# A change to a kernel

A Trainium2 kernel in raw Bass. Each change is traced through the code before it is run; then its result is given, and at the end why.

## The inputs

From the reference program:

~~~python
D_MODEL = 1024
BATCH = 1
SEQ = 256
DEPTH = 2
GRID_W = 64
CTX_LEN = 256
MIX_WIDTH = D_MODEL
RWKV_WIDTH = MIX_WIDTH // 2
CONV_WIDTH = MIX_WIDTH - RWKV_WIDTH
HEAD_SIZE = 64
RWKV_HEADS = RWKV_WIDTH // HEAD_SIZE
DECAY_LORA = 64
ICLR_LORA = 64
GATE_LORA = 128
CONV_K = 3
D_FF = 7 * D_MODEL // 2
N_EXPERTS = 8
TOP_K = 2
N_DENSE = (DEPTH + 1) // 2
N_MOE = DEPTH // 2
DN_ALPHA = (2 * DEPTH) ** 0.25
DN_BETA = (8 * DEPTH) ** -0.25
LN_EPS = 1e-5
GN_EPS = 64e-5
NORM_EPS = 1e-12
PROJ_SIZES = (RWKV_WIDTH, RWKV_WIDTH, RWKV_WIDTH, 2 * DECAY_LORA, 2 * ICLR_LORA, GATE_LORA, CONV_WIDTH, CONV_WIDTH, CONV_WIDTH)
PROJ_COLS = sum(PROJ_SIZES)
SPLIT_IDX = tuple(sum(PROJ_SIZES[:i + 1]) for i in range(len(PROJ_SIZES) - 1))
VALUE_GROUPS = (2, 8)
kernel_name = "hybrid_rwkv7_shortconv_moe_deepnorm_dit"
~~~

The reference program's inputs, by name, type and shape:

~~~text
x: float32 [1, 256, 1024]
c: float32 [1, 1024]
ctx: float32 [1, 256, 1024]
c_ctx: float32 [1024]
w_mod: float32 [2, 1024, 6144]
b_mod: float32 [2, 6144]
w_in: float32 [2, 1024, 3456]
rk_w0: float32 [2, 2, 512]
rk_w2: float32 [2, 2, 64, 512]
rk_a0: float32 [2, 2, 512]
rk_a2: float32 [2, 2, 64, 512]
rk_kk: float32 [2, 512]
rk_ka: float32 [2, 512]
rk_rk: float32 [2, 8, 64]
rk_g2: float32 [2, 128, 512]
rk_lnx_g: float32 [2, 512]
rk_lnx_b: float32 [2, 512]
conv_w: float32 [2, 3, 512]
w_out: float32 [2, 1024, 1024]
ln1_g: float32 [2, 1024]
ln1_b: float32 [2, 1024]
ln2_g: float32 [2, 1024]
ln2_b: float32 [2, 1024]
ffn_w1: float32 [1, 1024, 3584]
ffn_w3: float32 [1, 1024, 3584]
ffn_w2: float32 [1, 3584, 1024]
router_w: float32 [1, 1024, 8]
router_b: float32 [1, 8]
moe_w1: float32 [1, 8, 1024, 3584]
moe_w3: float32 [1, 8, 1024, 3584]
moe_w2: float32 [1, 8, 3584, 1024]
~~~

## The kernel

This version passes the check below. Parts that the changes do not touch are left out, as marked.

~~~python
import concourse.bass as bass
from concourse import mybir
from contextlib import ExitStack
def hybrid_kernel(nc, x, c, ctx, c_ctx, w_mod, b_mod, w_in, rk_w0, rk_w2, rk_a0, rk_a2, rk_kk, rk_ka, rk_rk, rk_g2,
                  rk_lnx_g, rk_lnx_b, conv_w, w_out, ln1_g, ln1_b, ln2_g, ln2_b, ffn_w1, ffn_w3, ffn_w2,
                  router_w, router_b, moe_w1, moe_w3, moe_w2, out):
    fp32 = mybir.dt.float32
    i32 = mybir.dt.int32
    f32r = mybir.dt.float32r
    ALU = mybir.AluOpType
    ACT = mybir.ActivationFunctionType
    AX = mybir.AxisListType
    P = 128
    L = w_mod.shape[0]
    D = x.shape[2]
    KD = D // P
    TC, TL = ctx.shape[1], x.shape[1]
    T = TC + TL
# ... lines 19 to 22 left out
    NT = T // P
    GRID = 64
    FF = ffn_w1.shape[2]
    NE = moe_w1.shape[1]
    DECAY = 0.6065306597126334
    ALPHA = float((2 * L) ** 0.25)
    LN_EPS, GN_EPS = 1e-5, 64e-5
    RING = 4
    UNIT = 2048
    MRING = 7
    MUNIT = 4096
# ... lines 34 to 39 stand in the diff
            return es.enter_context(nc.sbuf_tensor(name, shape, dt))
        sems = {}
        def sem(name):
            if name not in sems:
                sems[name] = es.enter_context(nc.semaphore(name))
            return sems[name]
        def wait(eng, name, value):
            if isinstance(value, int) and value <= 0:
# ... lines 48 to 54 stand in the diff
        keep = sb("keep", [P, 3, P])
        ident, heads, ones_t = keep[:, 0, :], keep[:, 1, :], keep[:, 2, :]
        tri_c = sb("tri_c", [P, 4, HS])
        above = sb("above", [P, P])
        ident_c = sb("ident_c", [P, HS])
        level_c = sb("level_c", [P, 2, 6, HS])
# ... lines 61 to 72 left out
        at = 0
# ... lines 74 to 82 left out
        o_hb = o_x + 2 * NP * NT * (P + 1)
        o_mix = o_hb + KD * T
        o_ring = o_mix + KD * T
# ... lines 86 to 92 left out
        def area(off, *dims):
            n = 1
            for d in dims:
                n *= d
            assert off + n <= SIZE, (off, n)
            v = arena[:, off:off + n]
            if len(dims) == 1:
                return v
            names = "abcdef"[:len(dims)]
            return v.rearrange(f"p ({' '.join(names)}) -> p {' '.join(names)}", **dict(zip(names, dims)))
# ... lines 103 to 105 left out
        X = area(o_x, KD, T)
        HB = area(o_hb, KD, T)
# ... lines 108 to 114 left out
        R = area(o, NP, T)
        K = area(o + 2048, NP, T)
        VTK = area(o_hb, NT, NP, P)
        RATE1 = area(o_hb + 2048, NP, T)
        V = area(o + 4096, NP, T)
# ... lines 120 to 159 left out
        HT = area(o_ln, 2, T)
# ... lines 161 to 166 left out
        ps = es.enter_context(nc.psum_tensor("bank", [P, 8, 512], fp32))
        bank = [ps[:, i, :] for i in range(8)]
        def pk(b, *dims):
            names = "abcdef"[:len(dims)]
            n = 1
            for d in dims:
                n *= d
            return bank[b][:, 0:n].rearrange(f"p ({' '.join(names)}) -> p {' '.join(names)}", **dict(zip(names, dims)))
# ... lines 175 to 183 left out
        def acc_unit(m, k):
            l, part = m // 3, m % 3
# ... lines 186 to 194 left out
        for l in range(L):
# ... lines 196 to 211 left out
            if l % 2 == 0:
# ... lines 213 to 222 left out
                for j, (nm, _, g) in enumerate(names):
# ... lines 224 to 227 left out
                    part, k = divmod(j - 1, 12)
# ... lines 229 to 240 left out
        def wait_split(eng, key):
            eng.wait_ge(sem("w_lo"), split_of[key] + 1)
        def split_hi(act, i):
            if i >= len(splits):
                return
            key = splits[i][0]
            wait_unit(act, key)
            if i >= 2:
                wait(act, *splits[i - 2][1])
            act.activation(split_views(key)[0], slot_view(key), ACT.Copy).then_inc(sem("w_hi"), 1)
        def split_lo(pool, i):
            hi, lo = split_views(splits[i][0])
            pool.wait_ge(sem("w_hi"), i + 1)
            pool.tensor_tensor(lo, slot_view(splits[i][0]), hi, ALU.subtract).then_inc(sem("w_lo"), 1)
# ... lines 255 to 257 left out
        def three(out_, pairs, first=True, last=True):
# ... lines 259 to 264 left out
        def wait_unit(eng, key):
            i = index[key]
            wait(eng, f"slot{i % RING}", 16 * (i // RING + 1))
# ... lines 268 to 273 left out
        def blk(i):
            return slice(32 * i, 32 * i + 32)
# ... lines 276 to 289 left out
                    updates[l_, st_, i_] = un
        UTOT = [updates[l_, 7, 3] for l_ in range(L)]
        def CTOK(l, ct):
            both = l < L - 1 or NP <= ct < 3 * NP + 2
            return slice(0, T) if both else slice(TC, T)
        def LTOK(l):
# ... lines 296 to 302 stand in the diff
        o_m = o_ring + 14 * UNIT
        table_at = [o_m + 5888]
        def table(*dims):
            n = 1
            for d in dims:
                n *= d
            v = area(table_at[0], *dims)
            table_at[0] += n
            return v
        logit = table(2, NE)
        top_v = table(2, 8)
        top_i = table(2, 8).bitcast(mybir.dt.uint32)
        top_f = table(2, 8)
        one_hot = table(2, 2, NE)
        gw = table(4, 2)
        chosen = table(2, NE)
        rank = table(2, NE)
        slot_f = table(4)
# ... lines 321 to 330 stand in the diff
        GSM = area(o_m, 768)
        SGM = area(o_m + 768, 768)
        GT = area(o_m + 1536, 6, P)
        YS = area(o_m + 2304, 768)
        XG = area(o_m + 3072, KD, SLOTS)
# ... lines 336 to 341 stand in the diff
            return MUNIT // (D if kind == "w2" else CHUNKS[s][1])
        def units_of(kind, s):
            n = (CHUNKS[s][1] if kind == "w2" else D) // P // unit_rows((kind, s, 0))
            return [(kind, s, part) for part in range(n)]
        order = []
        for s in range(NC):
            order += units_of("w1", s) + units_of("w3", s)
            if s:
                order += units_of("w2", s - 1)
        order += units_of("w2", NC - 1)
        NU = len(order)
        assert NU % MRING == 0
# ... lines 354 to 359 stand in the diff
                return [(ps[:, b:b + 2, :].rearrange("p b n -> p (b n)")[:, 0:768], slice(0, 768))]
            return [(bank[b][:, 0:n // 2], slice(0, n // 2)), (bank[b + 1][:, 0:n // 4], slice(n // 2, n // 2 + n // 4))]
# ... lines 362 to 390 stand in the diff
                e1_ = sp.value_load(it_i[0:1, bass.ds(i + 1, 1)], min_val=0, max_val=NE - 1)
                for j in range(MRING):
                    load(e1_, i + 1, j)
# ... lines 394 to 401 stand in the diff
                eng.dma_start(y[0:NS_A, 512 * h:512 * h + 512], YS[NS_A * h:NS_A * h + NS_A, 0:512]) \
                   .then_inc(sem("m_yo"), 16)
            for q in narrow:
                eng.dma_start(y[NS_A:SLOTS, 256 * q:256 * q + 256], YS[blk(q), 512:768]).then_inc(sem("m_yo"), 16)
        def moe_pool(pool):
# ... lines 407 to 409 left out
            for n in range(2):
                for t in range(2):
                    at = bass.IndirectOffsetOnAxis(ap=slot_i[:, 2 * n + t:2 * n + t + 1], axis=0)
                    nc.gpsimd.indirect_dma_start(slot_x, at, XTK[:, t], None).then_inc(sem("slot_x"), 16)
            pool.wait_ge(sem("slot_y"), 1)
            for t in range(2):
                for n in range(2):
                    at = bass.IndirectOffsetOnAxis(ap=slot_i[:, 2 * n + t:2 * n + t + 1], axis=0)
                    nc.gpsimd.indirect_dma_start(YG[:, n, t], None, slot_y, at).then_inc(sem(f"tok_y{t}"), 16)
        def moe_act(act, ln_act):
            for t in range(2):
                for h in range(2):
                    act.wait_ge(sem("xtkT"), 2 * t + h + 1)
                    act.activation(XTK[:, t, 512 * h:512 * h + 512], bank[1 + h][:], ACT.Copy).then_inc(sem("xtk"), 1)
            act.wait_ge(sem("gate_d"), 1)
            act.activation(gw[:, 1, :], gw[:, 0, :], ACT.Exp).then_inc(sem("gate_e"), 1)
            def rows(i):
                act.dma_start(XR, slot_x.rearrange("(i s) d -> i s d", s=SLOTS)[bass.ds(i, 1)][0]).then_inc(sem("m_xr"), 16)
            def gather(i):
                for r in range(2):
                    act.wait_ge(sem("m_ga"), 2 * i + r + 1)
                    act.activation(XG[:, 4 * r:4 * r + 4, :], pk(r, 4, SLOTS), ACT.Copy).then_inc(sem("m_xg"), 1)
            def gate_rows(i, s):
# ... lines 433 to 438 stand in the diff
                    act.wait_ge(sem("m_g"), NC * i + s + 1)
                    for src, cols in spans(0, s):
                        ins = act.activation(SGM[:, cols], src, ACT.Sigmoid)
                    ins.then_inc(sem("m_sig"), 1)
                    if s:
# ... lines 444 to 467 stand in the diff
                for h in range(2):
                    n = 2 * t + h
                    act.wait_ge(sem("outT"), n + 1)
                    ins = act.activation(OUTT[:, t, 512 * h:512 * h + 512], bank[n][:], ACT.Copy)
            ins.then_inc(sem("fin"), 1)
        def moe_dve(dve, ln_dve, modulate, link):
            modulate(1, 3, 3, 4, (1,), ("ln_x", 2 * KD), False)
            tt, ts = nc.vector.tensor_tensor, nc.vector.tensor_scalar
            dve.wait_ge(sem("iota"), 1)
            link(nc.vector.tensor_copy(io, io_i))
            dve.sem_inc(sem("m_s"), 1)
            dve.sem_inc(sem("m_g"), 1)
            dve.sem_inc(sem("m_gt"), 1)
            dve.wait_ge(sem("router_mm"), 1)
            dve.wait_ge(sem("router_load"), 32)
            link(tt(logit, pk(0, 2, NE), rb[:, None, :].to_broadcast([P, 2, NE]), ALU.add))
            for t in range(2):
                link(nc.vector.max(top_v[:, t], logit[:, t]))
                link(nc.vector.max_index(top_i[:, t], top_v[:, t], logit[:, t]))
            link(nc.vector.tensor_copy(top_f, top_i))
            tt(gw[:, 0, :], top_v[:, :, 1], top_v[:, :, 0], ALU.subtract).then_inc(sem("gate_d"), 1)
            for n in range(2):
                for t in range(2):
                    link(ts(one_hot[:, n, t], io[:, 0:NE], top_f[:, t, n:n + 1], None, ALU.is_equal))
            tt(chosen, one_hot[:, 0], one_hot[:, 1], ALU.add).then_inc(sem("chosen"), 1)
# ... lines 493 to 531 stand in the diff
                    for src, cols in spans(0, s):
                        ins = tt(SGM[:, cols], SGM[:, cols], src, ALU.mult)
                    ins.then_inc(sem("m_s"), 1)
                    dve.wait_ge(sem("m_unit"), NU * i + place[units_of("w3", s)[-1]] + 1)
                    dve.wait_ge(sem("m_s"), NC * i + s + 1 + 1)
# ... lines 537 to 546 stand in the diff
                stt(out=YG[:, 0, t], in0=YG[:, 1, t], scalar=gw[:, 3, t:t + 1], in1=YG[:, 0, t], op0=ALU.mult, op1=ALU.add) \
                    .then_inc(sem("m_fa"), 1)
            for m in range(KD):
                dve.wait_ge(sem("m_sc"), m // 2 + 1)
                stt(out=X[:, m, TC:T], in0=pk(m // 2, 2, TL)[:, m % 2], scalar=mc[:, 1, 1, 5 * KD + m:5 * KD + m + 1],
                    in1=X[:, m, TC:T], op0=ALU.mult, op1=ALU.add).then_inc(sem("z"), 1)
            ln_dve(3, slice(TC, T))
        def moe_pe(pe, ln_pe):
            mm = nc.tensor.matmul
# ... lines 556 to 569 left out
            pe.wait_ge(sem("chosen"), 1)
            ps = pk(3, 3, NE)
# ... lines 572 to 575 left out
            mm(ps[:, 2], ones_t, chosen[:, 1], start=False, stop=True).then_inc(sem("rank_mm"), 1)
            def gather(i):
                pe.wait_ge(sem("m_xr"), 16 * i)
                for r in range(2):
# ... lines 580 to 582 left out
                    ins.then_inc(sem("m_ga"), 1)
# ... lines 584 to 591 left out
            def wait_slot(i, j):
                n = used[j % MRING] + j // MRING + 1
                pe.wait_ge(sem(f"slot{j % MRING}"), 16 * (TURNS * i + n))
            def hidden(i, kind, s):
                pe.wait_ge(sem("m_s" if kind == "w1" else "m_g"), NC * i + s + 1)
                k = 0
                for u in units_of(kind, s):
                    wait_slot(i, place[u])
                    for r in range(unit_rows(u)):
                        ins = tiled(0 if kind == "w1" else 2, CHUNKS[s][1], XG[:, k, 0:NS_A], XG[:, k, NS_A:SLOTS],
                                    moe_slot(place[u])[:, r], k == 0, k == KD - 1)
                        k += 1
                    ins.then_inc(sem("m_unit"), 1)
            def turn(i, s):
                pe.wait_ge(sem("m_g"), NC * i + s + 1 + 1)
                pe.wait_ge(sem("m_gt"), NC * i + s + 1)
                dst, n = turned(4, s)
                for f in range(n):
                    ins = nc.tensor.transpose(dst[:, f], GSM[:, f * P:(f + 1) * P], ident)
                ins.then_inc(sem("m_tr"), 1)
            def down(i, s):
                pe.wait_ge(sem("m_gt"), NC * i + s + 1 + 1)
                if s == 0:
                    pe.wait_ge(sem("m_ys"), i + 1)
# ... lines 616 to 618 left out
                for u in units_of("w2", s):
                    wait_slot(i, place[u])
                    for r in range(unit_rows(u)):
                        h, q = f // na, f // nb
                        ins = tiled(6, D, GT[:, f % na, NS_A * h:NS_A * h + NS_A], GT[:, na + f % nb, NS_B * q:NS_B * q + NS_B],
                                    moe_slot(place[u])[:, r], s == 0 and f == 0, s == NC - 1 and f == n // P - 1)
                        f += 1
                    ins.then_inc(sem("m_unit"), 1)
            def item(i, more):
                pe.wait_ge(sem("m_xg"), 2 * i + 2)
                for s in range(NC):
                    hidden(i, "w1", s)
                    if s:
                        turn(i, s - 1)
                    hidden(i, "w3", s)
                    if s:
                        down(i, s - 1)
# ... lines 636 to 642 stand in the diff
                for k in range(4):
                    for t in range(2):
# ... lines 645 to 657 stand in the diff
                    ins = nc.tensor.transpose(pk(m // 2, 2, TL)[:, m % 2, t * P:(t + 1) * P], YG[:, 0, t, m * P:(m + 1) * P],
                                              ident)
                if m % 2:
                    ins.then_inc(sem("m_sc"), 1)
            ln_pe(3, slice(TC, T))
            for t in range(2):
                for h in range(2):
                    n = 2 * t + h
                    for k in range(4):
                        if t == 0:
                            pe.wait_ge(sem("ln_x"), 3 * KD + 4 * h + k + 1)
                        ins = nc.tensor.transpose(bank[n][:, k * P:(k + 1) * P], X[:, 4 * h + k, TC + P * t:TC + P * (t + 1)],
# ... lines 670 to 673 left out
        def _(sp):
            for i, (src, nk, nm, _) in enumerate(units):
                if i >= RING:
                    for free in units[i - RING][3]:
                        wait(sp, *free)
                for l in range(L):
                    if i == index[("out", l, 0)]:
                        sp.wait_ge(sem("y_done"), YTOT[l])
                        sp.wait_ge(sem("state_done"), UTOT[l])
                key = [k for k, v in index.items() if v == i][0]
                sp.dma_start(slot_view(key), src).then_inc(sem(f"slot{i % RING}"), 16)
            moe_sp(sp)
            sp.wait_ge(sem("fin"), 1)
            sp.dma_start(out[0].rearrange("(t p) d -> p t d", p=P), OUTT).then_inc(sem("out_dma"), 16)
            sp.wait_ge(sem("out_dma"), 16)
        @block.gpsimd
        def _(pool):
            pc = [0]
            def link(ins):
                pc[0] += 1
                ins.then_inc(sem("pool_chain"), 1)
                pool.wait_ge(sem("pool_chain"), pc[0])
# ... lines 696 to 729 left out
            pool.sem_inc(sem("consts"), 1)
            for l in range(L):
# ... lines 732 to 736 left out
                nc.gpsimd.tensor_tensor(Qflat, Qflat, qm[:].unsqueeze(2).to_broadcast([P, 2 * NP * NT, P + 1]),
                                        ALU.subtract).then_inc(sem("q_done"), 1)
# ... lines 739 to 763 left out
                for i, k in enumerate(list(range(NP, KD)) + list(range(NP))):
# ... lines 765 to 767 left out
                    nc.gpsimd.tensor_tensor(HL[k][:, rtok], MIX[:, k, rtok], HH[k][:, rtok], ALU.subtract) \
                        .then_inc(sem("mix_lo"), 1)
                if l == 0:
                    pool.wait_ge(sem("mix_lo"), KD)
                    nc.gpsimd.memset(area(o_mix, D), 0.0).then_inc(sem("slot_0"), 1)
                for i in range(split_of["out", l, 0] + 1, split_of["in", 1, 0] if l == 0 else len(splits)):
# ... lines 774 to 779 stand in the diff
            def load_params(l):
                if l:
                    wait(act, "par_T", l)
                srcs = [(b_mod[l], "b_mod"), (rk_w0[l], "w0"), (rk_a0[l], "a0"), (rk_kk[l], "kk"), (rk_ka[l], "ka"),
                        (rk_rk[l], "rk"), (rk_lnx_g[l], "lnxg"), (rk_lnx_b[l], "lnxb"), (conv_w[l], "conv"),
                        (ln1_g[l], "ln1g"), (ln1_b[l], "ln1b"), (ln2_g[l], "ln2g"), (ln2_b[l], "ln2b")]
# ... lines 786 to 800 left out
            act.activation(csig[:], ccol[:], ACT.Sigmoid).then_inc(sem("c_sig"), 1)
            for k in range(KD):
                act.wait_ge(sem("xT"), k + 1)
                act.activation(X[:, k, :], bank[k % 4][:], ACT.Copy).then_inc(sem("xT_act"), 1)
            def mod_rows(m):
                wait(act, "mod_mm", 8 + KD * m)
                wait(act, "mod_T", m)
                act.activation(mrow[:], bank[mod_bank[m]][:], ACT.Copy).then_inc(sem("mod_rows"), 1)
            def ln_act(n, tok, l, g, b):
                for k in range(KD):
# ... lines 811 to 813 left out
                    act.activation(SQ[:, k % 2, tok], X[:, k, tok], ACT.Square).then_inc(sem("ln_sq"), 1)
# ... lines 815 to 820 left out
            def hi_parts(n):
                for k in range(KD):
                    act.wait_ge(sem("h_ready"), KD * n + k + 1)
                    act.activation(HH[k][:, :], HT[:, k % 2], ACT.Copy).then_inc(sem("h_hi"), 1)
            mod_rows(0)
            for l in range(L):
                dst = [R[:, i] for i in range(NP)] + [K[:, i] for i in range(NP)] + [V[:, i] for i in range(NP)] + \
# ... lines 828 to 833 left out
                for ct in range(NCT):
                    if 0 <= ct - 16 < 2 * NP:
# ... lines 836 to 838 left out
                        act.activation(mrow[:], bank[6][:], ACT.Sigmoid, bias=pcol(l, "w0", i)).then_inc(sem("lora_sig"), 1)
                    if ct < len(dst):
# ... lines 841 to 843 left out
                        act.activation(dst[ct][:, tok], bank[ct % 4][:, tok], f).then_inc(sem("proj_act"), 1)
# ... lines 845 to 848 left out
                    if ct == 2:
                        act.wait_ge(sem("xa"), 2 * l + 1)
                        act.dma_start(x_store, X).then_inc(sem("x_out"), 16)
# ... lines 852 to 890 left out
                def corner(st, q):
# ... lines 892 to 896 left out
                    act.activation(lc, sc[:, :, :, 0:HS], ACT.Copy).then_inc(sem("act_lc"), 1)
                def turned(st, q):
                    cn = 8 * l + st
                    act.wait_ge(sem("pe_tk"), 2 * cn + q + 1)
                    act.activation(wk[q]["BK"][cn % 2], pk(4 * q + 3, 4, P), ACT.Copy).then_inc(sem("act_tab"), 1)
                def product(st, k):
                    cn = 8 * l + st
                    for q in range(2):
                        act.wait_ge(sem("pe_x"), (5 * cn + k - 1) * 2 + q + 1)
                        act.activation(wk[q]["XT"], ps[:, 4 * q:4 * q + 2, 0:2 * P], ACT.Copy).then_inc(sem("act_xs"), 1)
                def z_in(st, z, q):
                    act.wait_ge(sem("pe_zi"), 4 * (8 * l + st) + 2 * z + q + 1)
                    act.activation(wk[q]["ZI"], ps[:, 4 * q + 2:4 * q + 4, 2 * P:3 * P], ACT.Copy).then_inc(sem("act_zi"), 1)
                def z_out(st, z, q):
                    i = z if st < 4 else 1 - z
                    act.wait_ge(sem("pe_z"), 4 * (8 * l + st) + 2 * z + q + 1)
                    act.activation(wk[q]["ZS"][half(i)].rearrange("s h p n -> s h (p n)"),
                                   ps[half(i), 4 * q + 2:4 * q + 4, 3 * P:4 * P], ACT.Copy).then_inc(sem("act_z"), 1)
                def turned_last(st, q):
                    act.wait_ge(sem("pe_tt"), 2 * (8 * l + st) + q + 1)
                    act.activation(wk[q]["TF"], ps[:, 4 * q:4 * q + 2, P:2 * P], ACT.Copy).then_inc(sem("act_t5"), 1)
# ... lines 918 to 920 left out
                for t in range(NT):
                    act.wait_ge(sem("vT"), NT * l + t + 1)
                    act.activation(VTK[:, t], pk(t, NP, P), ACT.Copy).then_inc(sem("vtok"), 1)
# ... lines 924 to 928 left out
                for st in range(8):
# ... lines 930 to 940 left out
                    elif st == 6:
                        act.wait_ge(sem("x_out"), 16 * (l + 1))
                        act.wait_ge(sem("ex"), 8 * (l + 1))
                        act.dma_start(X, x_store).then_inc(sem("x_in"), 16)
                    if st == 7:
                        act.wait_ge(sem("conv"), NP * (l + 1))
                        for k in range(NP, KD):
                            act.activation(HH[k][:, LTOK(l)], MIX[:, k, LTOK(l)], ACT.Copy).then_inc(sem("mix_hi"), 1)
# ... lines 949 to 982 left out
                for k in range(NP):
                    act.wait_ge(sem("mix"), NP * l + k + 1)
                    act.activation(HH[k][:, rtok], MIX[:, k, rtok], ACT.Copy).then_inc(sem("mix_hi"), 1)
# ... lines 986 to 993 left out
                if l == 0:
# ... lines 995 to 1001 left out
                    for j, ((kind, _, g), _) in enumerate(splits[s0:s0 + 3 * NG]):
                        if kind == "w1":
                            for f in (2 * g, 2 * g + 1):
                                act.wait_ge(sem("ffn_h1"), f + 1)
                                wait(act, "ffn_s", f - 1)
                                act.activation(FS[:, f % 2], bank[f % 2][:], ACT.Sigmoid).then_inc(sem("ffn_sig"), 1)
# ... lines 1008 to 1021 left out
        def _(dve):
            ch = [0]
            def link(ins):
                ch[0] += 1
                ins.then_inc(sem("dve_chain"), 1)
                dve.wait_ge(sem("dve_chain"), ch[0])
# ... lines 1028 to 1041 left out
            def mod_cols(m):
                l, part = m // 3, m % 3
                dve.wait_ge(sem("mod_T"), m + 1)
                b = turn_bank[m]
                for i in range(4):
                    c0 = 16 * part + 8 * (i // 2) + i % 2
                    src = bank[b][:, i * P:(i + 1) * P].rearrange("p (q s) -> p q s", s=32)[:, :, 0:2]
                    bias = par[:, l, c0:c0 + 7:2].unsqueeze(2).to_broadcast([P, 4, 2])
                    dst = mc[:, l, :, c0:c0 + 7:2].rearrange("p s q -> p q s")
# ... lines 1051 to 1062 left out
            def modulate(l, n, shift, scale, streams, first, cut_):
                for k in range(KD):
                    dst = HT[:, k % 2] if cut_ else HB[:, k]
# ... lines 1066 to 1095 left out
            for l in range(L):
# ... lines 1097 to 1099 left out
                def conv(j):
                    stt = nc.vector.scalar_tensor_tensor
# ... lines 1102 to 1349 left out
                if l == 0:
                    modulate(0, 1, 3, 4, (0, 1), ("ln_x", 0), True)
                    def acc(g):
                        for m in range(KD):
                            dve.wait_ge(sem("ffn_y"), KD * g + m + 1)
                            src = bank[(4, 5, 7)[(KD * g + m) % 3]][:]
# ... lines 1356 to 1395 left out
        def _(pe):
            mm, mm_t = nc.tensor.matmul, nc.tensor.transpose
# ... lines 1398 to 1411 left out
            def mod_first():
                pe.wait_ge(sem("c_silu"), 1)
                for u in range(8):
                    key = ("mod", 0, u)
# ... lines 1416 to 1452 left out
            for l in range(L):
                n_act = 5 * NP + 3
                for ct in range(NCT):
                    key = ("in", l, ct // 2)
# ... lines 1457 to 1602 left out
                def solve(st, z, q):
# ... lines 1604 to 1607 left out
                    for p, h in pairs:
                        ins = mm(pk(4 * q + 2 + h, 8, HS)[half(i), 6 + p], w["TF"][half(h), p, half(i)],
                                 w["ZI"][half(h), h, half(p)], start=(p == 0 and h != i), stop=True,
                                 skip_group_check=True)
# ... lines 1612 to 1717 left out
                for ct in range(KD):
                    key = ("out", l, ct // 2)
# ... lines 1720 to 1732 left out
                if l == 0:
                    NG = FF // 256
                    s0 = split_of[("w1", 0, 0)]
                    for key, _ in splits[s0:s0 + 3 * NG]:
                        kind, _, g = key
# ... lines 1738 to 1783 left out
~~~

## The check

Each version is built for the chip and then run in the instruction-level simulator with its race detector on. The run must end, and the outputs must be finite and agree with the reference within bounds. A version can fail by a data race, a semaphore race, a deadlock, NaN or inf, wrong values, a read of memory that it has not written, or a refusal by the build. The simulator fills memory that was never written with NaN and refuses most reads of bytes that still belong to an earlier tile.

## Change 1, to the kernel above

~~~diff
--- before.py
+++ after.py
@@ -34,6 +34,9 @@
     SLOTS = 96
     CHUNKS = [(c, min(1024, FF - c)) for c in range(0, FF, 1024)]
     BIG = 1.0e6
+    NI = 5 + 6
+    CAP_A, CAP_B = 192, 32
+    S_AT = NI * SLOTS
     es = ExitStack()
     with es:
         def sb(name, shape, dt=fp32):
@@ -48,7 +51,7 @@
                 return
             eng.wait_ge(sem(name), value)
         x_store = nc.dram_tensor("x_store", [P, KD, T], fp32).ap()
-        n_slots = (NE + TL * 2 // SLOTS) * SLOTS
+        n_slots = (NI + 3) * SLOTS
         slot_x = nc.dram_tensor("slot_x", [n_slots, D], fp32).ap()
         slot_y = nc.dram_tensor("slot_y", [n_slots, D], fp32).ap()
         mean_w = sb("mean_w", [P, P])
@@ -296,7 +299,6 @@
             return slice(TC, T) if l == L - 1 else slice(0, T)
         def tmp_k(j):
             return tmp[:, j % 2]
-        NI = NE + TL * 2 // SLOTS
         NC = len(CHUNKS)
         rw = sb("rw", [P, KD, NE])
         rb = sb("rb", [P, NE])
@@ -321,10 +323,15 @@
         slot_i = table(4).bitcast(i32)
         io_i = table(P).bitcast(i32)
         io = table(P)
-        it_n = table(4, NE)
-        it_ge = table(2, NI, NE)[0:1]
-        it_f = table(4, NI)[0:1]
-        it_i = table(3 * NI)[0:1].bitcast(i32)
+        tabs = table(3, NE)
+        key = table(NE)
+        order_of = table(NE)
+        by_rank = table(NE, NE)
+        picked = table(NE, NE)
+        it_n = table(6, NE)
+        over = table(2, NE)
+        it_f = table(NI + 4)[0:1]
+        it_i = table(NI + 4)[0:1].bitcast(i32)
         XTK = area(o_mix, 2, D)
         OUTT = area(o_hb, 2, D)
         NS_A, NS_B = 64, 32
@@ -336,6 +343,12 @@
         XR = area(o_m + 3840, D)[0:SLOTS]
         YG = area(o_mix, 2, 2, D)
         SEL = area(o_m + 2304, 2, SLOTS)
+        XRS = area(o_hb, 2, D)
+        XGS = area(o_hb + 2 * D, KD, 256)
+        YSS = {"A": area(o_hb, 3, 512), "BC": area(o_hb + 1536, 2, 256)}
+        SG = {"A": area(o_mix, 3, 512), "BC": area(o_mix + 1536, 2, 256)}
+        GTS = {"A": area(o_mix + 2048, 3, 512), "BC": area(o_mix + 3584, 2, 256)}
+        row0 = {"A": 0, "B": CAP_A, "C": CAP_A + CAP_B}
         assert o_ring + MRING * MUNIT <= o_m and table_at[0] <= o_ln, (table_at, o_ln)
         def unit_rows(u):
             kind, s, _ = u
@@ -354,6 +367,27 @@
         TURNS = NU // MRING
         place = {u: j for j, u in enumerate(order)}
         used = [len(range(r, len(units), RING)) if r < RING else 0 for r in range(MRING)]
+        trio_order = []
+        for s in range(NC + 1):
+            runs = [("w1", "A", s)] + [("w2", who, s - 1) for who in "BC"] + [("w1", who, s) for who in "BC"] +                 [("w3", who, s) for who in "ABC"] + [("w2", "A", s)]
+            for kind, who, s_ in runs:
+                if 0 <= s_ < NC:
+                    trio_order += [(who,) + u for u in units_of(kind, s_)]
+        trio_place = {u: j for j, u in enumerate(trio_order)}
+        def trio_units(x, kind, s):
+            return [(x,) + u for u in units_of(kind, s)]
+        def trio_last(g, kind, s):
+            return trio_place[trio_units(g[-1], kind, s)[-1]]
+        def trio_nth(g, s):
+            return 2 * s + (g == "BC") + 1
+        def trio_psum(g, n):
+            if g == "A":
+                return ps[:, 0:3, 0:n // 2]
+            return pk(3, 2, 256)[:, :, 0:n // 4]
+        def trio_sbuf(tiles, g, n):
+            return tiles[g][:, :, 0:n // (2 if g == "A" else 4)]
+        def trio_y(g):
+            return ps[:, 4:7, :] if g == "A" else pk(7, 2, 256)
         def spans(b, s):
             n = CHUNKS[s][1]
             if n == 1024:
@@ -362,29 +396,42 @@
         def turned(b, s):
             n = CHUNKS[s][1] // 512 * 3
             return ps[:, b:b + 2, :].rearrange("p b (f n) -> p (b f) n", n=P)[:, 0:n], n
+        def ring_slot(j, u):
+            return area(o_ring + (j % MRING) * MUNIT, MUNIT).rearrange("p (k n) -> p k n", k=unit_rows(u))
         def moe_slot(j):
-            return area(o_ring + (j % MRING) * MUNIT, MUNIT).rearrange("p (k n) -> p k n", k=unit_rows(order[j]))
+            return ring_slot(j, order[j])
         def moe_sp(sp):
-            def load(e, i, j):
-                kind, s, part = order[j]
-                r0, n = P * unit_rows(order[j]) * part, P * unit_rows(order[j])
+            def rows_of(e, u):
+                kind, s, part = u
+                r0, n = P * unit_rows(u) * part, P * unit_rows(u)
                 if kind == "w2":
                     w, rows, cols = moe_w2, slice(CHUNKS[s][0] + r0, CHUNKS[s][0] + r0 + n), slice(0, D)
                 else:
                     w, rows, cols = moe_w1 if kind == "w1" else moe_w3, slice(r0, r0 + n), \
                         slice(CHUNKS[s][0], CHUNKS[s][0] + CHUNKS[s][1])
                 src = w[0][bass.ds(e, 1)][0, rows, cols] if e is not None else w[0, 0, rows, cols]
+                return src.rearrange("(k p) n -> p k n", p=P)
+            def load(e, i, j):
                 if i is not None:
                     sp.wait_ge(sem("m_unit"), NU * i + (j - MRING + 1))
                     sp.sem_inc(sem("m_turn"), 1)
-                sp.dma_start(moe_slot(j), src.rearrange("(k p) n -> p k n", p=P)) \
-                  .then_inc(sem(f"slot{j % MRING}"), 16)
+                sp.dma_start(moe_slot(j), rows_of(e, order[j])).then_inc(sem(f"slot{j % MRING}"), 16)
+            def load_trio(e, i, j):
+                sp.wait_ge(sem("m_unit"), NU * i + (NU + j - MRING + 1))
+                sp.sem_inc(sem("m_turn"), 1)
+                u = trio_order[j]
+                sp.dma_start(ring_slot(j, u[1:]), rows_of(e[u[0]], u[1:])).then_inc(sem(f"slot{j % MRING}"), 16)
             sp.wait_ge(sem("out_mm"), KD * L)
             for j in range(MRING):
                 load(None, None, j)
+            for j in range(MRING, NU):
+                load(None, 0, j)
             sp.wait_ge(sem("items"), 1)
-            last = sp.value_load(it_i[0:1, 2 * NI:2 * NI + 1], min_val=NE - 1, max_val=NI - 1)
-            with sp.Fori(0, last) as i:
+            last = sp.value_load(it_i[0:1, NI + 3:NI + 4], min_val=4, max_val=NI - 1)
+            e1_ = sp.value_load(it_i[0:1, 1:2], min_val=0, max_val=NE - 1)
+            for j in range(MRING):
+                load(e1_, 1, j)
+            with sp.Fori(1, last) as i:
                 e = sp.value_load(it_i[0:1, bass.ds(i, 1)], min_val=0, max_val=NE - 1)
                 for j in range(MRING, NU):
                     load(e, i, j)
@@ -394,8 +441,23 @@
             e = sp.value_load(it_i[0:1, bass.ds(last, 1)], min_val=0, max_val=NE - 1)
             for j in range(MRING, NU):
                 load(e, last, j)
-            sp.wait_ge(sem("m_ys"), last + 1 + 1)
-            results(sp, last, (), range(4))
+            three_e = {x: sp.value_load(it_i[0:1, NI + n:NI + n + 1], min_val=0, max_val=NE - 1)
+                       for n, x in enumerate("ABC")}
+            for j in range(len(trio_order)):
+                load_trio(three_e, last, j)
+            sp.wait_ge(sem("m_ys"), last + 3)
+            trio_results(sp, "A", range(6))
+            sp.wait_ge(sem("m_ys"), last + 4)
+            trio_results(sp, "C", range(4))
+        def trio_results(eng, x, parts):
+            y = slot_y[S_AT + row0[x]:S_AT + row0[x] + (CAP_A if x == "A" else CAP_B), :]
+            for n in parts:
+                if x == "A":
+                    b, h = n // 2, n % 2
+                    eng.dma_start(y[64 * b:64 * b + 64, 512 * h:512 * h + 512], YSS["A"][64 * h:64 * h + 64, b, :]) \
+                       .then_inc(sem("m_yo"), 16)
+                else:
+                    eng.dma_start(y[:, 256 * n:256 * n + 256], YSS["BC"][blk(n), x == "C", :]).then_inc(sem("m_yo"), 16)
         def results(eng, i, wide, narrow):
             y = slot_y.rearrange("(i s) d -> i s d", s=SLOTS)[bass.ds(i, 1)][0]
             for h in wide:
@@ -433,6 +495,33 @@
                 act.wait_ge(sem("m_tr"), NC * i + s + 1)
                 src, n = turned(4, s)
                 act.activation(GT[:, 0:n], src, ACT.Copy).then_inc(sem("m_gt"), 1)
+            def rows_trio():
+                act.dma_start(XRS, slot_x[S_AT:S_AT + 256, :].rearrange("(t p) d -> p t d", p=P)).then_inc(sem("m_xr"), 16)
+            def gather_trio(i):
+                for r in range(4):
+                    act.wait_ge(sem("m_ga"), 2 * i + (2 + r + 1))
+                    act.activation(XGS[:, 2 * r:2 * r + 2, :], pk(r, 2, 256), ACT.Copy).then_inc(sem("m_xg"), 1)
+            def trio_sig(i, g, s):
+                n = CHUNKS[s][1]
+                act.wait_ge(sem("m_unit"), NU * i + (NU + trio_last(g, "w1", s) + 1))
+                if s:
+                    act.wait_ge(sem("m_tr"), NC * i + (NC + trio_nth(g, s - 1)))
+                act.activation(trio_sbuf(SG, g, n), trio_psum(g, n), ACT.Sigmoid).then_inc(sem("m_sig"), 1)
+            def trio_turned(i, g, s):
+                n = CHUNKS[s][1]
+                act.wait_ge(sem("m_tr"), NC * i + (NC + trio_nth(g, s)))
+                act.activation(trio_sbuf(GTS, g, n), trio_psum(g, n), ACT.Copy).then_inc(sem("m_gt"), 1)
+            def item_trio(i):
+                for s in range(NC):
+                    trio_sig(i, "A", s)
+                    trio_sig(i, "BC", s)
+                    trio_turned(i, "A", s)
+                    trio_turned(i, "BC", s)
+                for j, g in enumerate(("A", "BC")):
+                    act.wait_ge(sem("m_unit"), NU * i + (NU + trio_last(g, "w2", NC - 1) + 1))
+                    act.activation(YSS[g], trio_y(g), ACT.Copy).then_inc(sem("m_ys"), 1)
+                act.wait_ge(sem("m_ys"), i + 4)
+                trio_results(act, "B", range(4))
             def item(i, more):
                 for s in range(NC):
                     act.wait_ge(sem("m_unit"), NU * i + place[units_of("w1", s)[-1]] + 1)
@@ -444,24 +533,29 @@
                         gate_rows(i, s - 1)
                     if s == 1 and more:
                         rows(i + 1)
+                    elif s == 1:
+                        rows_trio()
                 gate_rows(i, NC - 1)
                 if more:
                     gather(i + 1)
+                else:
+                    gather_trio(i)
                 act.wait_ge(sem("m_unit"), NU * i + NU)
                 act.wait_ge(sem("m_yo"), 96 * i + 1)
                 act.activation(YS, ps[:, 6:8, :].rearrange("p b n -> p (b n)")[:, 0:768], ACT.Copy).then_inc(sem("m_ys"), 1)
                 act.wait_ge(sem("m_ys"), i + 1 + 1)
-                results(act, i, range(2), range(4 if more else 0))
+                results(act, i, range(2), range(4))
             act.sem_inc(sem("m_yo"), 1)
             act.sem_inc(sem("m_ys"), 1)
             gather(0)
             act.wait_ge(sem("slot_x"), 64)
             act.wait_ge(sem("items"), 1)
-            last = act.value_load(it_i[0:1, 2 * NI:2 * NI + 1], min_val=NE - 1, max_val=NI - 1)
+            last = act.value_load(it_i[0:1, NI + 3:NI + 4], min_val=4, max_val=NI - 1)
             with act.Fori(0, last) as i:
                 item(i, True)
             item(last, False)
-            act.wait_ge(sem("m_yo"), 96 * last + 97)
+            item_trio(last)
+            act.wait_ge(sem("m_yo"), 96 * last + (97 + 16 * 14))
             act.sem_inc(sem("slot_y"), 1)
             ln_act(3, slice(TC, T), 1, "ln2g", "ln2b")
             for t in range(2):
@@ -493,39 +587,74 @@
             dve.wait_ge(sem("rank_mm"), 1)
             dve.wait_ge(sem("chosen"), 1)
             stt = nc.vector.scalar_tensor_tensor
-            ps = pk(3, 3, NE)
-            link(stt(out=rank, in0=ps[:, 0:2], scalar=1.0, in1=chosen, op0=ALU.add, op1=ALU.mult))
-            link(ts(it_n[:, 0], ps[:, 2], float(SLOTS), 1.0, ALU.is_gt, ALU.add))
-            link(stt(out=it_n[:, 0], in0=ps[:, 2], scalar=float(2 * SLOTS), in1=it_n[:, 0], op0=ALU.is_gt, op1=ALU.add))
-            link(nc.vector.tensor_tensor_scan(it_n[:, 1], ones_t[:, 0:NE], it_n[:, 0], 0.0, ALU.mult, ALU.add))
-            link(tt(it_n[:, 2], it_n[:, 1], it_n[:, 0], ALU.subtract))
-            link(ts(it_n[:, 2], it_n[:, 2], float(SLOTS), -1.0, ALU.mult, ALU.add))
-            link(tt(rank, rank, it_n[:, 2:3, :].to_broadcast([P, 2, NE]), ALU.add))
+            count = it_n[:, 2]
+            link(nc.vector.tensor_copy(count, pk(3, 3, NE)[:, 2]))
+            link(stt(out=rank, in0=pk(3, 3, NE)[:, 0:2], scalar=1.0, in1=chosen, op0=ALU.add, op1=ALU.mult))
+            link(ts(rank, rank, -1.0, None, ALU.add))
             for t in range(2):
                 ins = ts(SEL[:, t], io[:, 0:SLOTS], rank[:, t, 0:1], None, ALU.is_equal)
             ins.then_inc(sem("m_sel"), 1)
+            def reduce_(out_, in_):
+                return nc.vector.tensor_reduce(out=out_, in_=in_, axis=AX.X, op=ALU.add)
+            sq = [P, NE, NE]
+            dve.wait_ge(sem("iota"), 2)
+            link(stt(out=key, in0=count, scalar=float(NE), in1=tabs[:, 0], op0=ALU.mult, op1=ALU.add))
+            link(tt(picked, key[:, None, :].to_broadcast(sq), key.unsqueeze(2).to_broadcast(sq), ALU.is_gt))
+            link(reduce_(order_of, picked))
+            link(tt(by_rank, order_of.unsqueeze(2).to_broadcast(sq), io[:, None, 0:NE].to_broadcast(sq), ALU.is_equal))
+            cap, base = it_n[:, 0], it_n[:, 1]
+            for n in range(2):
+                link(tt(picked, by_rank, tabs[:, 1 + n:2 + n, :].to_broadcast(sq), ALU.mult))
+                link(reduce_(it_n[:, n], picked))
+            link(tt(count, count, cap, ALU.subtract))
+            link(ts(over[:, 0], count, 0.0, None, ALU.is_gt))
+            link(stt(out=over[:, 0], in0=count, scalar=float(SLOTS), in1=over[:, 0], op0=ALU.is_gt, op1=ALU.add))
+            link(nc.vector.tensor_tensor_scan(over[:, 1], ones_t[:, 0:NE], over[:, 0], 0.0, ALU.mult, ALU.add))
+            link(tt(it_n[:, 3], over[:, 1], over[:, 0], ALU.subtract))
+            link(ts(it_n[:, 3], it_n[:, 3], float(SLOTS), float(5 * SLOTS), ALU.mult, ALU.add))
+            link(tt(it_n[:, 4], cap, base, ALU.add))
+            link(tt(it_n[:, 3], it_n[:, 3], it_n[:, 4], ALU.subtract))
+            two = [P, 2, NE]
+            link(tt(logit, rank, it_n[:, 0:1, :].to_broadcast(two), ALU.is_ge))
+            link(tt(logit, logit, it_n[:, 3:4, :].to_broadcast(two), ALU.mult))
+            link(tt(rank, rank, it_n[:, 1:2, :].to_broadcast(two), ALU.add))
+            link(tt(rank, rank, logit, ALU.add))
             for n in range(2):
                 link(tt(one_hot[:, n], one_hot[:, n], rank, ALU.mult))
             link(nc.vector.tensor_reduce(out=slot_f, in_=one_hot.rearrange("p n t e -> p (n t) e"), axis=AX.X, op=ALU.add))
             nc.vector.tensor_copy(slot_i, slot_f).then_inc(sem("slots"), 1)
+            link(tt(picked[0:1], by_rank[0:1].rearrange("p e r -> p r e"),
+                    io[0:1, None, 0:NE].to_broadcast([1, NE, NE]), ALU.mult))
+            link(reduce_(it_n[0:1, 5], picked[0:1]))
+            eid = it_n[0:1, 5]
+            link(nc.vector.tensor_copy(it_f[:, 0:1], eid[:, 0:1]))
+            link(nc.vector.tensor_copy(it_f[:, 1:5], eid[:, 2:6]))
+            link(nc.vector.tensor_copy(it_f[:, NI:NI + 1], eid[:, 1:2]))
+            link(nc.vector.tensor_copy(it_f[:, NI + 1:NI + 3], eid[:, 6:8]))
+            link(tt(picked[0:1, 0:NI - 5], io[0:1, 0:NI - 5].unsqueeze(2).to_broadcast([1, NI - 5, NE]),
+                    over[0:1, 1:2, :].to_broadcast([1, NI - 5, NE]), ALU.is_ge))
+            link(reduce_(it_f[:, 5:NI], picked[0:1, 0:NI - 5]))
+            link(ts(it_f[:, 5:NI], it_f[:, 5:NI], float(NE - 1), None, ALU.min))
+            link(ts(it_f[:, NI + 3:NI + 4], over[0:1, 1, NE - 1:NE], 4.0, None, ALU.add))
+            nc.vector.tensor_copy(it_i, it_f).then_inc(sem("items"), 1)
             dve.wait_ge(sem("gate_e"), 1)
             link(ts(gw[:, 2, :], gw[:, 1, :], 1.0, None, ALU.add))
             link(nc.vector.reciprocal(gw[:, 2, :], gw[:, 2, :]))
             link(tt(gw[:, 3, :], gw[:, 1, :], gw[:, 2, :], ALU.mult))
-            link(tt(it_ge[:, 0], io[0:1, 0:NI].unsqueeze(2).to_broadcast([1, NI, NE]),
-                    it_n[0:1, 1:2, :].to_broadcast([1, NI, NE]), ALU.is_ge))
-            link(tt(it_ge[:, 1], it_ge[:, 0], it_n[0:1, 0:1, :].to_broadcast([1, NI, NE]), ALU.mult))
-            link(nc.vector.tensor_reduce(out=it_f[:, 0], in_=it_ge[:, 0], axis=AX.X, op=ALU.add))
-            link(nc.vector.tensor_reduce(out=it_f[:, 1], in_=it_ge[:, 1], axis=AX.X, op=ALU.add))
-            link(ts(it_f[:, 0], it_f[:, 0], float(NE - 1), None, ALU.min))
-            link(tt(it_f[:, 1], io[0:1, 0:NI], it_f[:, 1], ALU.subtract))
-            link(ts(it_f[:, 1], it_f[:, 1], 2.0, None, ALU.min))
-            link(stt(out=it_f[:, 2], in0=it_f[:, 1], scalar=float(2 * NE), in1=it_f[:, 0], op0=ALU.mult, op1=ALU.add))
-            link(ts(it_f[:, 3], it_n[0:1, 1, NE - 1:NE].to_broadcast([1, NI]), -1.0, None, ALU.add))
-            link(nc.vector.tensor_copy(it_i[:, 0:NI], it_f[:, 0]))
-            link(nc.vector.tensor_copy(it_i[:, NI:2 * NI], it_f[:, 2]))
-            nc.vector.tensor_copy(it_i[:, 2 * NI:3 * NI], it_f[:, 3]).then_inc(sem("items"), 1)
             dve.wait_ge(sem("items"), 1)
+            def item_trio():
+                def times(g, s):
+                    n = CHUNKS[s][1]
+                    v = trio_sbuf(SG, g, n)
+                    return tt(v, v, trio_psum(g, n), ALU.mult)
+                for s in range(NC):
+                    for g in ("A", "BC"):
+                        dve.wait_ge(sem("m_sig"), NC * last + (NC + trio_nth(g, s)))
+                        times(g, s).then_inc(sem("m_s"), 1)
+                    for g in ("A", "BC"):
+                        dve.wait_ge(sem("m_unit"), NU * last + (NU + trio_last(g, "w3", s) + 1))
+                        dve.wait_ge(sem("m_s"), NC * last + (NC + trio_nth(g, s) + 1))
+                        times(g, s).then_inc(sem("m_g"), 1)
             def item(i):
                 for s in range(NC):
                     dve.wait_ge(sem("m_sig"), NC * i + s + 1)
@@ -537,10 +666,11 @@
                     for src, cols in spans(2, s):
                         ins = tt(GSM[:, cols], SGM[:, cols], src, ALU.mult)
                     ins.then_inc(sem("m_g"), 1)
-            last = dve.value_load(it_i[0:1, 2 * NI:2 * NI + 1], min_val=NE - 1, max_val=NI - 1)
+            last = dve.value_load(it_i[0:1, NI + 3:NI + 4], min_val=4, max_val=NI - 1)
             with dve.Fori(0, last) as i:
                 item(i)
             item(last)
+            item_trio()
             for t in range(2):
                 dve.wait_ge(sem(f"tok_y{t}"), 32)
                 link(ts(YG[:, 0, t], YG[:, 0, t], gw[:, 2, t:t + 1], None, ALU.mult))
@@ -636,7 +766,93 @@
                 turn(i, NC - 1)
                 if more:
                     gather(i + 1)
+                else:
+                    gather_trio(i)
                 down(i, NC - 1)
+            def gather_trio(i):
+                pe.wait_ge(sem("m_xr"), 16 * i + 16)
+                for r in range(4):
+                    for k in (2 * r, 2 * r + 1):
+                        for t in range(2):
+                            ins = nc.tensor.transpose(pk(r, 2, 256)[:, k % 2, t * P:(t + 1) * P],
+                                                      XRS[:, t, k * P:(k + 1) * P], ident)
+                    ins.then_inc(sem("m_ga"), 1)
+            def wide(b, n, x64, w, first, last_):
+                for h in range(2):
+                    for c in range(2):
+                        ins = mm(bank[b][64 * h + 32 * c:64 * h + 32 * c + 32, 0:n // 2], x64[:, 32 * c:32 * c + 32],
+                                 w[:, n // 2 * h:n // 2 * (h + 1)], start=first, stop=last_)
+                return ins
+            def narrow(dst, n, x32, w, first, last_):
+                for q in range(4):
+                    ins = mm(dst[blk(q), :], x32, w[:, n // 4 * q:n // 4 * (q + 1)], start=first, stop=last_,
+                             skip_group_check=True)
+                return ins
+            def wait_trio(i, j):
+                pe.wait_ge(sem(f"slot{j % MRING}"), 16 * (TURNS * i + (TURNS + used[j % MRING] + j // MRING + 1)))
+            def hidden_trio(i, x, kind, s):
+                n, k, g = CHUNKS[s][1], 0, "A" if x == "A" else "BC"
+                if kind == "w3":
+                    pe.wait_ge(sem("m_s"), NC * i + (NC + trio_nth(g, s) + 1))
+                elif s:
+                    pe.wait_ge(sem("m_gt"), NC * i + (NC + trio_nth(g, s - 1) + 1))
+                for u in trio_units(x, kind, s):
+                    j = trio_place[u]
+                    wait_trio(i, j)
+                    for r in range(unit_rows(u[1:])):
+                        w = ring_slot(j, u[1:])[:, r]
+                        if x == "A":
+                            for b in range(3):
+                                ins = wide(b, n, XGS[:, k, 64 * b:64 * b + 64], w, k == 0, k == KD - 1)
+                        else:
+                            ins = narrow(trio_psum(g, n)[:, x == "C"], n, XGS[:, k, row0[x]:row0[x] + CAP_B], w,
+                                         k == 0, k == KD - 1)
+                        k += 1
+                    ins.then_inc(sem("m_unit"), 1)
+            def turn_trio(i, g, s):
+                n = CHUNKS[s][1]
+                pe.wait_ge(sem("m_g"), NC * i + (NC + trio_nth(g, s) + 1))
+                src, dst = trio_sbuf(SG, g, n), trio_psum(g, n)
+                for b in range(3 if g == "A" else 2):
+                    for f in range(n // (256 if g == "A" else 512)):
+                        ins = nc.tensor.transpose(dst[:, b, f * P:(f + 1) * P], src[:, b, f * P:(f + 1) * P], ident)
+                ins.then_inc(sem("m_tr"), 1)
+            def down_trio(i, x, s):
+                n, f, g = CHUNKS[s][1], 0, "A" if x == "A" else "BC"
+                nf = n // (256 if x == "A" else 512)
+                pe.wait_ge(sem("m_gt"), NC * i + (NC + trio_nth(g, s) + 1))
+                for u in trio_units(x, "w2", s):
+                    j = trio_place[u]
+                    wait_trio(i, j)
+                    for r in range(unit_rows(u[1:])):
+                        w, at, f_ = ring_slot(j, u[1:])[:, r], f // nf, f % nf
+                        first, last_ = s == 0 and f == 0, s == NC - 1 and f == n // P - 1
+                        if x == "A":
+                            for b in range(3):
+                                ins = wide(4 + b, D, GTS["A"][:, b, f_ * P + 64 * at:f_ * P + 64 * at + 64], w, first, last_)
+                        else:
+                            ins = narrow(trio_y(g)[:, x == "C"], D,
+                                         GTS["BC"][:, x == "C", f_ * P + 32 * at:f_ * P + 32 * at + 32], w, first, last_)
+                        f += 1
+                    ins.then_inc(sem("m_unit"), 1)
+            def item_trio(i):
+                pe.wait_ge(sem("m_xg"), 2 * i + 6)
+                for s in range(NC):
+                    hidden_trio(i, "A", "w1", s)
+                    if s:
+                        down_trio(i, "B", s - 1)
+                        down_trio(i, "C", s - 1)
+                    hidden_trio(i, "B", "w1", s)
+                    hidden_trio(i, "C", "w1", s)
+                    for x in "ABC":
+                        hidden_trio(i, x, "w3", s)
+                    turn_trio(i, "A", s)
+                    if s == 0:
+                        pe.wait_ge(sem("m_ys"), i + 2)
+                    down_trio(i, "A", s)
+                    turn_trio(i, "BC", s)
+                down_trio(i, "B", NC - 1)
+                down_trio(i, "C", NC - 1)
             pe.wait_ge(sem("xtk"), 4)
             pe.wait_ge(sem("m_sel"), 1)
             for r in range(2):
@@ -645,13 +861,15 @@
                         ins = mm(pk(r, 4, SLOTS)[:, k], XTK[:, t, (4 * r + k) * P:(4 * r + k + 1) * P], SEL[:, t],
                                  start=(t == 0), stop=(t == 1))
                 ins.then_inc(sem("m_ga"), 1)
+            item(0, True)
             pe.wait_ge(sem("items"), 1)
-            last = pe.value_load(it_i[0:1, 2 * NI:2 * NI + 1], min_val=NE - 1, max_val=NI - 1)
-            for i in range(NE - 2):
+            last = pe.value_load(it_i[0:1, NI + 3:NI + 4], min_val=4, max_val=NI - 1)
+            for i in (1, 2):
                 item(i, True)
-            with pe.Fori(NE - 2, last) as i:
+            with pe.Fori(3, last) as i:
                 item(i, True)
             item(last, False)
+            item_trio(last)
             for m in range(KD):
                 for t in range(2):
                     pe.wait_ge(sem("m_fa"), t + 1)
@@ -774,6 +992,13 @@
                     split_lo(pool, i)
             pool.wait_ge(sem("mix"), NP * L)
             nc.gpsimd.iota(io_i, [[1, P]], base=0, channel_multiplier=0).then_inc(sem("iota"), 1)
+            caps = [SLOTS, CAP_A] + 4 * [SLOTS] + 2 * [CAP_B]
+            bases = [0, S_AT] + [SLOTS * i for i in range(1, 5)] + [S_AT + CAP_A, S_AT + CAP_A + CAP_B]
+            keys = [BIG] + list(range(NE - 2, -1, -1))
+            for i, row in enumerate((keys, caps, bases)):
+                for e in range(NE):
+                    ins = nc.gpsimd.memset(tabs[:, i, e:e + 1], float(row[e]))
+            ins.then_inc(sem("iota"), 1)
             moe_pool(pool)
         @block.scalar
         def _(act):
~~~

### Trace

**1. The diff, hunk by hunk.**
- Constants: NI = 11, CAP_A = 192, CAP_B = 32, S_AT = 1056; DRAM `n_slots` = 14·96 = 1344.
- Tables: `it_ge` goes; `tabs`, `key`, `order_of`, `by_rank`, `picked`, `over` arrive; `it_f`/`it_i` have 15 entries.
- New arena views: XRS, XGS, YSS over o_hb; SG, GTS over o_mix.
- `trio_order` and helpers: PSUM banks 0-2 (A) and 3 (B, C) for hidden; 4-6 (A) and 7 (B, C) for the result.
- SP: item 0's loads precede `items`; a trio stream of loads; results on `m_yo`.
- ACT: `rows_trio`, `gather_trio`, `item_trio`; semaphores m_xr, m_xg, m_sig, m_gt, m_ys, m_yo.
- DVE: new ranking code; `item_trio` on m_s, m_g.
- PE: item 0 before `items`, `gather_trio`, `item_trio` on m_ga, m_unit, m_tr.
- Pool: memsets of `tabs`, a second `iota` increment.

**2. Space.** Fixed tables from `logit` to `io` take 400 words. The old tail was 32+208+52+39 = 331; the new one is 24+8+8+64+64+48+16+15+15 = 262. The table shrinks. XRS 2048 + XGS 2048 = 4096 fills o_hb's KD·T = 8·512. SG 1536+512 and GTS 1536+512 fill o_mix exactly. S_AT + 256 = 1312 is under 1344.

**3. Who fills `tabs` first?** Pool memsets, with the last doing `ins.then_inc(sem("iota"), 1)`. DVE has `dve.wait_ge(sem("iota"), 2)` before the read of `tabs[:, 0]`. Both increments come from the one Pool queue, in order. What earlier tenant held those words lies in omitted layout lines; `io_i` nearby is written by Pool at the same time. The zero fill of slot_x is also omitted.

**4. Ranking.** `picked[e,e'] = key[e'] > key[e]`, so `order_of` is the rank. Expert 0 has key BIG, rank 0, cap 96, base 0, so item 0 is expert 0 as `load(None, 0, j)` assumes. `it_f[0]` = rank 0, `[1:5]` = ranks 2-5, `[11]` = rank 1, `[12:14]` = ranks 6, 7. Bases agree: 0, 1056, 96..384, 1248, 1280. Overflow slots: rank + base + (480 + 96·start − cap − base), item 5 + start, matching `io >= over[1]`. `last` = 4 + total. The arithmetic agrees.

**5. Does item 0 on PE, now before `items`, overwrite bank 3 while DVE reads it?** DVE's two reads of `pk(3,3,NE)` are linked before SEL; PE has `pe.wait_ge(sem("m_sel"), 1)` earlier. Closed. DVE and ACT reach `items` without needing PE's item, so no cycle.

**6. Ring counts.** CHUNKS are 1024 three times, then 512: 7 units per matrix, NU = 21, TURNS = 3. `trio_order` has 63 units, 9 turns. `load_trio` j=0 waits m_unit ≥ 21·last + 15, meaning unit 14, the prior occupant of slot 0, is consumed. PE waits 16·(3·last + 3 + used + j//7 + 1), which is the matching load. At j=62 this is turn 8 of slot 6. PE's order per s (A w1; B, C w2 of s−1; B, C w1; A, B, C w3; A w2; finally B, C w2 of 3) equals `runs`. Counts agree.

**7. Semaphore values around the last item.** m_xg stands at 2·last+2, and four gathers give 2·last+6, the PE wait. m_xr: 16·last + 16 agrees. m_yo: 1 + 96·(last+1) + 16·14 (6+4+4 DMAs) = 96·last + 97 + 224, agreeing with `(97 + 16 * 14)`. m_ys: last+2 after the item, then +3, +4, which are SP's waits. m_gt, m_s, m_g each start at 1 and get NC per item, so trio n is NC·last + NC + n + 1, as waited on.

**8. Buffer and bank reuse.** `gather_trio` writes banks 0-3 after `turn(i, NC - 1)`, which waits for m_g of the last chunk; DVE's reads of 0-3 are over. SG over XTK: ACT passed `act.wait_ge(sem("slot_x"), 64)`. YSS over XRS: PE's transposes of XRS precede m_ga, which ACT waited on. Banks 6 and 7: `if s == 0: pe.wait_ge(sem("m_ys"), i + 2)` covers A, and B, C come later on PE. Hidden tiles: w1 at s waits for m_gt of s−1. No unordered pair appears.

**9. Layout of matmul outputs.** For A, `wide` puts each (h, c) in its own 32-partition quadrant, N ≤ 512. After transposition, hidden block f is found at `f_*P + 64*at` with nf = 4; for narrow, `32*at` with nf = 2 (in the last chunk, of 512, nf is 2 and 1). Both indexings are right.

**10. Do B and C, which share a bank, disturb each other in the hidden stage?** `trio_psum("BC")` is bank 3, B at columns 0-255, C at 256-511. All eight k of B run before C's first. C's start clears B's written bits, but B's group is finished and its data stays. Harmless here.

**11. The same question for the result bank.** `trio_y("BC")` is `pk(7, 2, 256)`: B at columns 0-255 and C at 256-511 of bank 7, all four quadrants each. `first, last_ = s == 0 and f == 0, ...`, so each group stays open over s = 0..3. PE's order, by hand:
- s=1: `down_trio(i, "B", 0)`, f=0 with start=True on quadrants 0-3, then f=1..7 adding. B holds its chunk 0 sum.
- then `down_trio(i, "C", 0)`, f=0 with start=True on the same four quadrants of bank 7.
- s=2: `down_trio(i, "B", 1)`, f=0 with start=False.

The Trainium skill's PSUM page states that the first matmul of a group clears the written bits of the whole 2 KiB bank in each quadrant its output touches, and that a later matmul without that flag overwrites where the bit is clear. C's start therefore clears B's bits in columns 0-255. B's matmul at s=1, f=0 overwrites all its columns, discarding the sum over hidden rows 0-1023. Later B matmuls add again, because f=0 set the bits and no start follows. C loses nothing. All is in order on one queue, so no race arises.

**12. Does the loss reach the output?** B is the rank 6 expert; its rows 1248-1279 go out through `trio_results(act, "B", range(4))` and are gathered into YG by `slot_i`. Of its 3584 hidden rows, 1024 are missing for every token it serves in the trio. The result is finite. Only an expert with no tokens would hide it; with 512 assignments over eight experts that is unlikely.

**13. Weighing.** Counts, loads and reuse close. The interleaved open groups in bank 7 give a certain loss on every schedule, without NaN and without a race. The omitted fill of slot_x and the layout under `tabs` are lesser unknowns. The forecast is wrong values.

Verdict before the run: it gives wrong values (chance of passing: 8 in 100).

### Result

The version passed the check.

## Why change 1 passed

A near version failed with a data race:

~~~text
PsumBankConflict: PSUM bank conflict (core 0): PE WRITE(bank) and the earlier DVE READ(bank) both use PSUM bank 3, partitions 0-31, and nothing orders them: the earlier instruction is DVE instruction #1226 and engine PE is only synchronized with DVE instructions through #1217.
Prior Instruction I-6853 : DVE TensorTensor wait:S[dve_chain]>=184 out=[dt.float32@arena_set+47464:[[49968, 128], [1, 8]]] in=[dt.float32@bank_set+1552:[[4096, 128], [1, 8]], dt.float32@arena_set+47448:[[49968, 128], [1, 8]]] op=AluOpType.subtract  update:S[dve_chain]++1
[cut]
~~~

From that version to this one:

~~~diff
--- before.py
+++ after.py
@@ -588,6 +588,7 @@
             dve.wait_ge(sem("chosen"), 1)
             stt = nc.vector.scalar_tensor_tensor
-            cnt = pk(3, 3, NE)
-            link(stt(out=rank, in0=cnt[:, 0:2], scalar=1.0, in1=chosen, op0=ALU.add, op1=ALU.mult))
+            count = it_n[:, 2]
+            link(nc.vector.tensor_copy(count, pk(3, 3, NE)[:, 2]))
+            link(stt(out=rank, in0=pk(3, 3, NE)[:, 0:2], scalar=1.0, in1=chosen, op0=ALU.add, op1=ALU.mult))
             link(ts(rank, rank, -1.0, None, ALU.add))
             for t in range(2):
@@ -598,5 +599,5 @@
             sq = [P, NE, NE]
             dve.wait_ge(sem("iota"), 2)
-            link(stt(out=key, in0=cnt[:, 2], scalar=float(NE), in1=tabs[:, 0], op0=ALU.mult, op1=ALU.add))
+            link(stt(out=key, in0=count, scalar=float(NE), in1=tabs[:, 0], op0=ALU.mult, op1=ALU.add))
             link(tt(picked, key[:, None, :].to_broadcast(sq), key.unsqueeze(2).to_broadcast(sq), ALU.is_gt))
             link(reduce_(order_of, picked))
@@ -606,7 +607,7 @@
                 link(tt(picked, by_rank, tabs[:, 1 + n:2 + n, :].to_broadcast(sq), ALU.mult))
                 link(reduce_(it_n[:, n], picked))
-            link(tt(it_n[:, 2], cnt[:, 2], cap, ALU.subtract))
-            link(ts(over[:, 0], it_n[:, 2], 0.0, None, ALU.is_gt))
-            link(stt(out=over[:, 0], in0=it_n[:, 2], scalar=float(SLOTS), in1=over[:, 0], op0=ALU.is_gt, op1=ALU.add))
+            link(tt(count, count, cap, ALU.subtract))
+            link(ts(over[:, 0], count, 0.0, None, ALU.is_gt))
+            link(stt(out=over[:, 0], in0=count, scalar=float(SLOTS), in1=over[:, 0], op0=ALU.is_gt, op1=ALU.add))
             link(nc.vector.tensor_tensor_scan(over[:, 1], ones_t[:, 0:NE], over[:, 0], 0.0, ALU.mult, ALU.add))
             link(tt(it_n[:, 3], over[:, 1], over[:, 0], ALU.subtract))
~~~

The place where the near version broke is bank 3. PE now runs `item(0, True)` before `pe.wait_ge(sem("items"), 1)`, and the item's w3 output uses banks 2 and 3, where DVE reads the expert counts. The order left is `pe.wait_ge(sem("m_sel"), 1)`. DVE's bank reads must therefore precede the SEL instruction that increments `m_sel`. `link(nc.vector.tensor_copy(count, pk(3, 3, NE)[:, 2]))` and the linked `rank` read do; later lines use `count` in SBUF.

The near version read `cnt[:, 2]` from the bank after SEL. Its message names a subtract reading bank_set+1552: 3·512 + 16, the third group of 8. It is nine DVE instructions after the last SEL, matching #1226 against #1217. The `key` read also came too late. The rule is the message's, and the Trainium skill's PSUM page agrees: engines sharing a bank and quadrant must be ordered. In the parent, the count reads stood before SEL and PE waited for `items` before any item.

The trace's bank 7 fault is still in this version. By the skill's rule, C's start makes B's next chunk overwrite its first. The pass does not say why it went unseen; a loss within bounds or a B that serves no tokens would each explain it, and nothing printed decides between them. On a chip: not run.

The trace in hindsight. Step 11 carried the whole-bank clearing measured on silicon straight into a forecast about the simulator. Its order of B and C starts is right, and the overwrite follows from the skill page for a chip.

Step 12 then called a harmless B "unlikely" because 512 assignments are spread over eight experts. The printed code is laid out for an uneven spread: `order_of` sorts by count with expert 0 forced first, so B gets the second smallest of the other seven, and `caps` gives it `CAP_B` = 32, against 192 for rank 1. How many tokens B serves, and how far the missing 1024 of 3584 hidden rows move the output against the bounds, was not computed. Its "Only an expert with no tokens would hide it" was also too strong, because a loss within the bounds would pass as well, so whether a loss there fails the check was left open.

Step 5 closed the real risk correctly with `m_sel`. The counts in steps 2, 6 and 7 hold.

To carry over. When a matmul stream is moved ahead of a semaphore wait, list every other engine's read of its PSUM banks and check that each precedes the increment of the wait that remains. For interleaved open groups in one bank, forecast the overwrite and whether its loss exceeds the bounds separately.
